# A change to a kernel

A Trainium2 kernel in Tile. Each change is traced through the code before it is run; then its result is given, and at the end why.

## The inputs

From the reference program:

~~~python
D_MODEL = 1024
BATCH = 1
SEQ = 512
DEPTH = 1
ATTN_HEADS = 8
ATTN_KV_HEADS = 2
ATTN_HEAD_DIM = 128
IDX_HEADS = 4
IDX_HEAD_DIM = 64
TOPK_MAX = 256
Q_BLOCK = 128
ROPE_THETA = 500000.0
ROPE_FRACTION = 4
SSD_EXPAND = 2
SSD_D_INNER = SSD_EXPAND * D_MODEL
SSD_HEAD_DIM = 64
SSD_HEADS = SSD_D_INNER // SSD_HEAD_DIM
SSD_GROUPS = 4
SSD_STATE = 128
SSD_CONV = 4
SSD_CHUNK = 128
SSD_CONV_CH = SSD_D_INNER + 2 * SSD_GROUPS * SSD_STATE
MEM_LEN = 256
MEM_HEADS = 4
MEM_HEAD_DIM = D_MODEL // MEM_HEADS
PEER_HEADS = 8
PEER_N_KEYS = 128
PEER_N_EXPERTS = PEER_N_KEYS * PEER_N_KEYS
PEER_KEY_DIM = 128
PEER_TOPK = 16
PEER_TOKEN_BLOCK = 128
N_BRANCHES = 2
EPS = 1e-6
IN_SPLIT_SIZES = (
    ATTN_HEADS * ATTN_HEAD_DIM,
    ATTN_KV_HEADS * ATTN_HEAD_DIM,
    ATTN_KV_HEADS * ATTN_HEAD_DIM,
    IDX_HEADS * IDX_HEAD_DIM,
    IDX_HEAD_DIM,
    IDX_HEADS,
    SSD_D_INNER,
    SSD_CONV_CH,
    SSD_HEADS,
    N_BRANCHES * D_MODEL,
)
~~~

The reference program's inputs, by name, type and shape:

~~~text
x: float32 [1, 512, 1024]
mem: float32 [1, 256, 1024]
positions: int32 [1, 512]
norm_mix_g: float32 [1, 1024]
w_in: float32 [1, 1024, 9060]
conv_w: float32 [1, 4, 1, 3072]
conv_b: float32 [1, 3072]
dt_bias: float32 [1, 32]
a_log: float32 [1, 32]
d_skip: float32 [1, 32]
ssd_norm_g: float32 [1, 2048]
w_attn_branch: float32 [1, 1024, 1024]
w_ssd_branch: float32 [1, 2048, 1024]
w_out: float32 [1, 1024, 1024]
norm_cross_g: float32 [1, 1024]
norm_mem_g: float32 [1, 1024]
w_cross_q: float32 [1, 1024, 1024]
w_cross_kv: float32 [1, 1024, 2048]
w_cross_out: float32 [1, 1024, 1024]
norm_ffn_g: float32 [1, 1024]
w_peer_q: float32 [1, 1024, 2048]
peer_sub_keys: float32 [1, 8, 2, 128, 128]
peer_u: float32 [1, 16384, 1024]
peer_v: float32 [1, 16384, 1024]
norm_final_g: float32 [1024]
~~~

## The kernel

This version passes the check below. Parts that the changes do not touch are left out, as marked.

~~~python
import math
from contextlib import ExitStack
import numpy as np
import concourse.bass as bass
import concourse.tile as tile
from concourse import mybir
from concourse._compat import with_exitstack
F32 = mybir.dt.float32
R = mybir.dt.float32r
F16 = mybir.dt.float16
BF = mybir.dt.bfloat16
I32 = mybir.dt.int32
U32 = mybir.dt.uint32
AF = mybir.ActivationFunctionType
OP = mybir.AluOpType
AX = mybir.AxisListType
PSUM = bass.MemoryType.PSUM
DRAM = bass.MemoryType.DRAM
T = 512
D = 1024
KC = 8
NEG = -1.0e38
TAKEN = -3.0e38
LIMIT = -2.0e38
EPS = 1e-6
PC = {}
# ... lines 27 to 31 left out
NPRM = _at
CC = {}
# ... lines 34 to 38 left out
NCST = _at
CH_IQ, CH_MISC, CH_K, CH_V, CH_XBC, CH_Q, CH_Z, CH_G = 0, 2, 3, 5, 7, 31, 39, 55
N_CH = 71
N_KEPT = 64
DENSE = 384
NTB = DENSE // 128
TG = 16
A8 = 8
P1G, P2G = 2, 0
NEARLY = 2
DELAY = 3
@with_exitstack
def tile_hybrid(ctx, tc, xT, memT, pos, prm, cst, win, wab, wsb, wou, wcq, wckv, wco, wpq, subk, uT, utab, vtab,
                gffn, gfin, out):
    nc = tc.nc
    V, S, G, TE, SY = nc.vector, nc.scalar, nc.gpsimd, nc.tensor, nc.sync
    const = ctx.enter_context(tc.tile_pool(name="const", bufs=1))
    dram = ctx.enter_context(tc.tile_pool(name="dram", bufs=1, space=DRAM))
    cs = const.tile([128, NCST], F32, name="cs")
    pr = const.tile([128, NPRM], F32, name="pr")
    ones = const.tile([128, 128], F32, name="ones")
    onet = const.tile([128, 1], F32, name="onet")
    zero4 = const.tile([128, 4], F32, name="zero4")
    def cc(n, w=None):
        return cs[:, CC[n]:CC[n] + (w or 128)]
    def pc(n, j=0):
        return pr[:, PC[n] + j:PC[n] + j + 1]
# ... lines 66 to 68 left out
    def split(hi, lo, src, lo_eng=None):
        S.copy(hi, src)
        return (lo_eng or V).tensor_tensor(lo, src, hi.bitcast(F32), op=OP.subtract)
    def rsqrt_small(pool, ss, n, scale):
        v = pool.tile([128, 4], F32, name="rq_v", tag="rq_v", bufs=2)[:, :n]
        yi = pool.tile([128, 4], I32, name="rq_i", tag="rq_i", bufs=2)[:, :n]
        q = pool.tile([128, 4], F32, name="rq_q", tag="rq_q", bufs=2)[:, :n]
        V.tensor_scalar(v, ss, scale, EPS, op0=OP.mult, op1=OP.add)
        V.tensor_scalar(yi, v.bitcast(I32), -0.5, 1597463007.0, op0=OP.mult, op1=OP.add)
        y = yi.bitcast(F32)
        for _ in range(3):
            V.tensor_tensor(q, y, y, op=OP.mult)
            V.scalar_tensor_tensor(q, q, -0.5, v, op0=OP.mult, op1=OP.mult)
            V.scalar_tensor_tensor(y, q, 1.5, y, op0=OP.add, op1=OP.mult)
        return y
# ... lines 84 to 88 left out
    wp = pre.enter_context(tc.tile_pool(name="wp", bufs=2))
    sl = pre.enter_context(tc.tile_pool(name="sl", bufs=6))
    pp = pre.enter_context(tc.tile_pool(name="pp", bufs=3, space=PSUM))
    def slot(name, dt=F32):
        return sl.tile([128, KC, T], dt, name=name, tag="slot")
    def psum(tag="mm", name=None):
        return pp.tile([128, 512], F32, name=name or tag, tag=tag, bufs={"mm": 3, "sm": 3, "ac": 2}[tag])
    def wtile(src, eng=None):
        raw = wp.tile([128, KC, 128], F32, name="wr", tag="wr", bufs=3)
        SY.dma_start(raw, src)
        hi = wp.tile([128, KC, 128], R, name="wh", tag="wh")
        lo = wp.tile([128, KC, 128], R, name="wl", tag="wl")
        split(hi, lo, raw, eng or G)
        return hi, lo
    def mm3(ps, w, xh, xl, n=T, m=128, first=True, last=True, late_xl=False):
        hi, lo = w
        a, b, c = (hi, xh), (hi, xl), (lo, xh)
        order = [(*p, k) for k in range(KC) for p in (a, b)] + [(*c, k) for k in range(KC)]
        if late_xl:
            order = [(*p, k) for p in (a, c, b) for k in range(KC)]
        for i, (w_, x_, k) in enumerate(order):
            TE.matmul(ps[:m, :n], w_[:, k, :m], x_[:, k, :n], start=first and i == 0,
                      stop=last and i == len(order) - 1)
    def square(src, n, eng=None):
        sq = gen("sq")[:, :n]
        if eng is None:
            S.activation(sq, src, AF.Square)
        else:
            eng.tensor_tensor(sq, src, src, op=OP.mult)
        return sq
    def sum_small(ps, sq, n, first=True, last=True):
        nb = n // 128
        if first:
            TE.matmul(ps[:, :nb], ones, zero4[:, :nb], start=True, stop=False)
        for b in range(nb):
            TE.matmul(ps[:, b:b + 1], sq[:, b * 128:(b + 1) * 128], ones[:, 0:1], start=False,
                      stop=last and b == nb - 1)
    def add_square(acc, src, n, first):
        if first:
            S.activation(acc, src, AF.Square)
        else:
            V.tensor_tensor(acc, acc, square(src, n), op=OP.add)
    def rsqrt_bc(ss, n, width):
        return bcast(rsqrt_small(const, ss[:, :n // 128], n // 128, 1.0 / width), n)
    def bcast(y, n):
        pb = psum("sm", "ps_rs")
        for b in range(n // 128):
            TE.matmul(pb[:, b * 128:(b + 1) * 128], y[:, b:b + 1].to_broadcast([128, 128]), ident,
                      start=True, stop=True)
        return pb[:, :n]
    def norm_chunk(k, src, gname, H, L, n, rs):
        t = gen("nt")[:, :n]
        V.scalar_tensor_tensor(t, src, pc(gname, k), rs, op0=OP.mult, op1=OP.mult)
        split(H[:, k, :n], L[:, k, :n], t)
    atx = ExitStack()
    at = atx.enter_context(tc.tile_pool(name="at", bufs=1))
    wkA = ExitStack()
    wk = wkA.enter_context(tc.tile_pool(name="wk", bufs=2))
    GEN = {"gen": 11}
    def gen(name, dt=F32, p=128):
        tag = name if name in GEN else "gen"
        return wk.tile([p, T], dt, name=name, tag=tag, bufs=GEN[tag])
    x_sb = slot("x_sb")
    gH, gL = slot("gH", R), slot("gL", R)
    SY.dma_start(pr, prm)
    early = []
    for k in range(KC):
        SY.dma_start(x_sb[:, k, :], xT[:, k, :])
        x_k = x_sb[:, k, :]
        if k == 1:
            early.append(wtile(win[0], V))
        S.activation(gH[:, k, :], x_k, AF.Copy, scale=pc("g_mix", k))
        V.scalar_tensor_tensor(gL[:, k, :], x_k, pc("g_mix", k), gH[:, k, :].bitcast(F32),
                               op0=OP.mult, op1=OP.subtract)
        if k == 0:
            ssx = gen("ssx")
            S.activation(ssx, x_k, AF.Square)
        else:
            G.tensor_tensor(ssx, ssx, square(x_k, T), op=OP.add)
        if k == 5:
            SY.dma_start(cs, cst)
            posi = gen("posi", I32)
            SY.dma_start(posi, bass.AP(tensor=pos.tensor, offset=pos.offset, ap=[[0, 128], [1, T]]))
    ss = psum("ac", "ss")
    early += [wtile(win[1]), wtile(win[2])]
    posf = gen("posf")
    V.tensor_copy(posf, posi)
    trig = {}
    def tables(j, nm):
        ang = gen("ang")
        kk = gen("angk")
        V.tensor_scalar(ang, posf, cs[:, CC["inv"] + j:CC["inv"] + j + 1], None, op0=OP.mult)
        V.tensor_scalar(kk, ang, 1.0 / (2 * math.pi), None, op0=OP.mult)
        V.tensor_scalar(kk, kk, 12582912.0, None, op0=OP.add)
# ... lines 183 to 186 left out
        for c in (c1, c2, c3):
            V.scalar_tensor_tensor(ang, kk, -c, ang, op0=OP.mult, op1=OP.add)
        V.tensor_scalar(ang, ang, -3.1415925, 3.1415925, op0=OP.max, op1=OP.min)
        sn = wk.tile([128, T], F32, name=f"sin_{nm}", bufs=1)
        co = wk.tile([128, T], F32, name=f"cos_{nm}", bufs=1)
        S.activation(sn, ang, AF.Sin)
        S.activation(co, ang, AF.Sin, scale=0.5)
        V.tensor_tensor(co, co, co, op=OP.mult)
        V.tensor_scalar(co, co, -2.0, 1.0, op0=OP.mult, op1=OP.add)
        trig[nm] = (co, sn)
    iq = [wk.tile([128, T], F32, name=f"iq{c}", bufs=1) for c in range(2)]
    kT = [wk.tile([128, T], F32, name=f"kT{c}", bufs=1) for c in range(2)]
    raw = []
    for c in range(4):
        if c == 3:
            early.append(wtile(win[CH_K]))
        raw.append(psum("mm", "ps_in"))
        mm3(raw[c], early[c], gH, gL)
        if c == 0:
# ... lines 206 to 214 left out
    for k in range(KC):
# ... lines 216 to 219 left out
        if k == 4:
            V.tensor_tensor(kT[0], raw[3], rs, op=OP.mult)
    tables(1, "i")
    tables(0, "q")
    def proj(ch, m=128):
        ps = psum("mm", "ps_in")
        mm3(ps, wtile(win[ch]), aH, aL, m=m)
        return ps
    def rope(ps, dst, kind, p=128):
        co, sn = trig[kind]
        if ps is not None:
            S.copy(dst[:p], ps[:p])
        t = gen("rp_t")
        blocks = [(0, 64)] if kind == "q" else [(o, o + 64) for o in range(0, p, 64)]
        for o, _ in blocks:
            V.tensor_tensor(t[o:o + 32], dst[o + 32:o + 64], sn[o + 32:o + 64], op=OP.mult)
            V.tensor_tensor(t[o + 32:o + 64], dst[o:o + 32], sn[o:o + 32], op=OP.mult)
        e = blocks[-1][1]
        V.tensor_tensor(dst[:e], dst[:e], co[:e], op=OP.mult)
        V.tensor_tensor(dst[:e], dst[:e], t[:e], op=OP.add)
    ik = wk.tile([128, T], F32, name="ik", bufs=1)
# ... lines 241 to 249 left out
    iw = wk.tile([128, 4, 4], F32, name="iw", bufs=1)
    vt = wk.tile([128, 4, 256], F32, name="vt", bufs=1)
    masks = [None] + [wk.tile([128, (b + 1) * 128], BF, name=f"mask{b}", bufs=1) for b in range(1, 4)]
    def choose():
# ... lines 254 to 257 left out
        for b in range(1, 4):
            n = (b + 1) * 128
            sc = wk.tile([128, T], F32, name="sc", tag="sc", bufs=2)
            for h in range(4):
                p0 = 64 * (h % 2)
                ps = psum("sm", "ps_ix")
                TE.matmul(ps[:, :n], iq[h // 2][p0:p0 + 64, b * 128:(b + 1) * 128], ik[p0:p0 + 64, :n],
                          start=True, stop=True)
                rl = gen("rl")
                S.activation(rl[:, :n], ps[:, :n], AF.Relu)
                if h == 0:
                    V.tensor_scalar(sc[:, :n], rl[:, :n], iw[:, b, h:h + 1], None, op0=OP.mult)
                else:
                    V.scalar_tensor_tensor(sc[:, :n], rl[:, :n], iw[:, b, h:h + 1], sc[:, :n],
                                           op0=OP.mult, op1=OP.add)
                yield
            V.tensor_tensor(sc[:, n - 128:n], sc[:, n - 128:n], cneg, op=OP.add)
            m8 = wk.tile([128, 16, 8], F32, name="m8", tag="m8", bufs=2)
            for r in range(16):
                V.max(out=m8[:, r, :], in_=sc[:, :n])
                V.match_replace(out=sc[:, :n], in_to_replace=m8[:, r, :], in_values=sc[:, :n], imm_value=TAKEN)
                yield
            V.tensor_scalar(masks[b], sc[:, :n], LIMIT, NEG, op0=OP.is_gt, op1=OP.mult)
    def steps():
        ST = at.tile([64, T], F32, name="ST")
        ab = gen("ab", p=32)
        S.activation(ab, dx, AF.Abs)
        S.activation(ab, ab, AF.Exp, scale=-1.0)
        S.activation(ab, ab, AF.Ln, bias=onet[:32])
        V.scalar_tensor_tensor(ST[0:32], dx, 0.0, ab, op0=OP.max, op1=OP.add)
        na = at.tile([32, 1], F32, name="na")
        S.activation(na, pr[:32, PC["a_log"]:PC["a_log"] + 1], AF.Exp)
        V.tensor_scalar(na, na, -1.0, None, op0=OP.mult)
        V.tensor_scalar(ST[32:64], ST[0:32], na, None, op0=OP.mult)
        yield
        ps_dt = psum("sm", "ps_dt")
        for c in range(4):
            TE.transpose(ps_dt[:, c * 64:(c + 1) * 64], ST[:, c * 128:(c + 1) * 128], ident[:64, :64])
        dtm = at.tile([128, 4, 64], F32, name="dtm")
        V.tensor_copy(dtm.rearrange("p a b -> p (a b)"), ps_dt[:, :256])
        adt = at.tile([128, 128], F32, name="adt")
        V.tensor_copy(adt.rearrange("p (a b) -> p a b", a=4), dtm[:, :, 32:64])
        yield
        ps_a = psum("sm", "ps_a")
        TE.matmul(ps_a[:, :128], tri, adt, start=True, stop=True)
        acs = at.tile([128, 4, 32], F32, name="acs")
        V.tensor_copy(acs.rearrange("p a b -> p (a b)"), ps_a[:, :128])
        one1 = at.tile([128, 128], F32, name="one1")
        V.memset(one1, 1.0)
        ps_t = psum("sm", "ps_t")
        TE.matmul(ps_t[:, :128], one1, adt, start=True, stop=True)
        dte = at.tile([128, 4, 32], F32, name="dte")
        cdec = at.tile([128, 4, 32], F32, name="cdec")
        V.tensor_tensor(dte, ps_t[:, :128].rearrange("p (a b) -> p a b", a=4), acs, op=OP.subtract)
        S.activation(dte, dte, AF.Exp)
        S.activation(cdec.rearrange("p a b -> p (a b)"), ps_t[:, :128], AF.Exp)
        yield
        ps_at = psum("sm", "ps_at")
        for c in range(4):
            TE.transpose(ps_at[:32, c * 128:(c + 1) * 128], acs[:, c, :], ident)
        acT = gen("acT", p=32)
        V.tensor_copy(acT, ps_at[:32])
        acd = dram.tile([32, T], F32, name="acd")
        SY.dma_start(acd, acT)
        made.append((dtm, acs, dte, cdec, acd))
        yield
    made = []
    stepper = steps()
    chooser = choose()
    def choose_some(n):
        for _ in range(n):
            next(chooser, None)
    for c in range(2):
        if c == 0:
            rope(None, kT[0], "q")
        else:
            rope(proj(CH_K + c), kT[c], "q")
    for c in range(2):
        ps = proj(CH_V + c)
        vT = gen("vT")
        S.copy(vT, ps)
        ps2 = psum("sm", "ps_v")
        for b in range(4):
            TE.transpose(ps2[:, b * 128:(b + 1) * 128], vT[:, b * 128:(b + 1) * 128], ident)
        S.copy(vt[:, :, c * 128:(c + 1) * 128], ps2.rearrange("p (a b) -> p a b", a=4))
    xs = [slot("xs0"), slot("xs1")]
    def xchunk(j):
        return xs[j // 8][:, j % 8, :]
    bT = [at.tile([128, T], F32, name=f"bT{g}") for g in range(4)]
    cT = [at.tile([128, T], F32, name=f"cT{g}") for g in range(4)]
    def conv(j, dst):
        ps = proj(CH_XBC + j)
        t = gen("cv")
        cw = PC["conv_w"] + 4 * j
        S.activation(t, ps, AF.Identity, bias=pc("conv_b", j), scale=pr[:, cw + 3:cw + 4])
        for k in range(1, 4):
            V.scalar_tensor_tensor(t[:, k:], ps[:, :T - k], pr[:, cw + 3 - k:cw + 4 - k], t[:, k:],
                                   op0=OP.mult, op1=OP.add)
        S.activation(dst, t, AF.Silu)
        if j:
            choose_some(3)
    zd = dram.tile([16, 128, T], F32, name="zd")
    gad = dram.tile([16, 128, T], F32, name="gad")
    def spill(ch, dst, func):
        ps = proj(ch)
        t = gen("spill")
        S.activation(t, ps, func, scale=0.5 if func == AF.Tanh else 1.0)
        S.dma_start(dst, t)
    for g in range(4):
        for j in range(4):
            conv(4 * g + j, xchunk(4 * g + j))
            spill(CH_Z + 4 * g + j, zd[4 * g + j], AF.Silu)
            if 4 * g + j:
                next(stepper, None)
        conv(16 + g, bT[g])
        conv(20 + g, cT[g])
    choose_some(100)
    dtm, acs, dte, cdec, acd = made[0]
    oH, oL = slot("oH", R), slot("oL", R)
    for h in range(8):
        kv = h // 4
        qT = gen("qT")
        rope(proj(CH_Q + h), qT, "q")
        po = psum("ac", "po")
        for b in range(4):
            n = (b + 1) * 128
            ps = psum("sm", "ps_l")
            TE.matmul(ps[:, :n], qT[:, b * 128:(b + 1) * 128], kT[kv][:, :n], start=True, stop=True)
            lg = gen("lg")
            st = wk.tile([128, 4], F32, name="st", tag="st", bufs=8)
            V.tensor_tensor_reduce(lg[:, :n], ps[:, :n], masks[b] if b else cneg, 1.0, -3.0e38, OP.add, OP.max,
                                   accum_out=st[:, 0:1])
            sc_ = 128 ** -0.5
            V.tensor_scalar(st[:, 1:2], st[:, 0:1], -sc_, None, op0=OP.mult)
            S.activation(lg[:, :n], lg[:, :n], AF.Exp, bias=st[:, 1:2], scale=sc_, accum_out=st[:, 2:3])
            V.reciprocal(st[:, 3:4], st[:, 2:3])
            V.tensor_scalar(lg[:, :n], lg[:, :n], st[:, 3:4], None, op0=OP.mult)
            pt_ps = psum("sm", "pt_ps")
            for s in range(b + 1):
                TE.transpose(pt_ps[:, s * 128:(s + 1) * 128], lg[:, s * 128:(s + 1) * 128], ident)
            pt = gen("pt")
            S.copy(pt[:, :n], pt_ps[:, :n])
            for s in range(b + 1):
                TE.matmul(po[:, b * 128:(b + 1) * 128], vt[:, s, kv * 128:(kv + 1) * 128],
                          pt[:, s * 128:(s + 1) * 128], start=s == 0, stop=s == b)
        split(oH[:, h, :], oL[:, h, :], po)
        spill(CH_G + h, gad[h], AF.Tanh)
    wkA.close()
    wkB = ExitStack()
    wk = wkB.enter_context(tc.tile_pool(name="wkb", bufs=2, reuse_waits="tile"))
    GEN.update(gen=3, z=2, th=1)
    def prep(g, c):
        cols = slice(c * 128, (c + 1) * 128)
        acb = wk.tile([128, 8, 128], F32, name="acb", tag="acb")
        SY.dma_start(acb, bass.AP(tensor=acd.tensor, offset=acd.offset + g * 8 * T + c * 128,
                                  ap=[[0, 128], [T, 8], [1, 128]]))
        ea = None
        if c > 0:
            ea = wk.tile([128, 4, 128], F32, name="ea", tag="ea")
            for u in range(2):
                SY.dma_start(ea[64 * u:64 * u + 64],
                             bass.AP(tensor=acd.tensor, offset=acd.offset + (g * 8 + u) * T + c * 128,
                                     ap=[[0, 64], [2 * T, 4], [1, 128]]))
        pcb = psum("sm", "pcb")
        TE.matmul(pcb[:, :128], bT[g][:, cols], cT[g][:, cols], start=True, stop=True)
        if c < 3:
            TE.transpose(pcb[:, 128:256], bT[g][:, cols], ident)
        px = psum("sm", "px")
        for j in range(4):
            TE.transpose(px[:, j * 128:(j + 1) * 128], xchunk(4 * g + j)[:, cols], ident)
        E = wk.tile([128, 8, 128], F32, name="E", tag="E")
        for h in range(8):
            V.tensor_scalar(E[:, h, :], acb[:, h, :], acs[:, c, g * 8 + h:g * 8 + h + 1], 0.0,
                            op0=OP.subtract, op1=OP.min)
        cbm = wk.tile([128, 128], F32, name="cbm", tag="cbm")
        V.tensor_tensor(cbm, pcb[:, :128], tri, op=OP.mult)
        S.activation(E, E, AF.Exp)
        xdt = wk.tile([128, 8, 64], F32, name="xdt", tag="xdt")
        V.tensor_tensor(xdt, px.rearrange("p (h d) -> p h d", h=8),
                        dtm[:, c, g * 8:g * 8 + 8, None].to_broadcast([128, 8, 64]), op=OP.mult)
        if c > 0:
            S.activation(ea, ea, AF.Exp)
        bt = xde = None
        if c < 3:
            bt = wk.tile([128, 128], F32, name="bt", tag="bt")
            S.copy(bt, pcb[:, 128:256])
            xde = wk.tile([128, 8, 64], F32, name="xde", tag="xde")
            G.tensor_tensor(xde, xdt, dte[:, c, g * 8:g * 8 + 8, None].to_broadcast([128, 8, 64]), op=OP.mult)
        G.tensor_tensor(E[:, :5], E[:, :5], cbm[:, None, :].to_broadcast([128, 5, 128]), op=OP.mult)
        V.tensor_tensor(E[:, 5:], E[:, 5:], cbm[:, None, :].to_broadcast([128, 3, 128]), op=OP.mult)
        return E, xdt, ea, bt, xde
    def finish(g, c, made, state):
        E, xdt, ea, bt, xde = made
        cols = slice(c * 128, (c + 1) * 128)
        yt = wk.tile([128, 4, 128], F32, name="yt", tag="yt")
        if c > 0:
            pf = psum("sm", "pf")
            for j in range(4):
                TE.matmul(pf[:, j * 128:(j + 1) * 128], state[:, j * 128:(j + 1) * 128], cT[g][:, cols],
                          start=True, stop=True)
            V.tensor_tensor(yt, pf.rearrange("p (a b) -> p a b", a=4), ea, op=OP.mult)
        ns = None
        if c < 3:
            pst = psum("ac", "pst")
            TE.matmul(pst, bt, xde.rearrange("p h d -> p (h d)"), start=True, stop=True)
            ns = wk.tile([128, 512], F32, name="state", tag="state")
            if c == 0:
                S.copy(ns, pst)
            else:
                V.tensor_tensor(ns.rearrange("p (h d) -> p h d", h=8), state.rearrange("p (h d) -> p h d", h=8),
                                cdec[:, c, g * 8:g * 8 + 8, None].to_broadcast([128, 8, 64]), op=OP.mult)
                V.tensor_tensor(ns, ns, pst, op=OP.add)
        py = psum("ac", "py")
        for j in range(4):
            for u in range(2):
                TE.matmul(py[64 * u:64 * u + 64, j * 128:(j + 1) * 128], xdt[:, 2 * j + u, :],
                          E[:, 2 * j + u, :], start=True, stop=True)
        if c > 0:
            V.tensor_tensor(yt, yt, py.rearrange("p (a b) -> p a b", a=4), op=OP.add)
        else:
            S.copy(yt, py.rearrange("p (a b) -> p a b", a=4))
        for j in range(4):
            xc = xchunk(4 * g + j)[:, cols]
            V.scalar_tensor_tensor(xc, xc, pc("d_skip", 4 * g + j), yt[:, j, :], op0=OP.mult, op1=OP.add)
        return ns
    ssy = const.tile([128, T], F32, name="ssy", tag="rsf")
    def ygate(m):
        z = gen("z")
        SY.dma_start(z, zd[m])
        y = xchunk(m)
        (V if m >= 12 else G).tensor_tensor(y, y, z, op=OP.mult)
        add_square(ssy, y, T, m == 0)
    def attn_out(m):
        th = gen("th")
        SY.dma_start(th, gad[m])
        psa = psum("mm", "psa")
        mm3(psa, wtile(wab[m]), oH, oL)
        V.scalar_tensor_tensor(t1[:, m, :], th, 1.0, psa, op0=OP.add, op1=OP.mult)
    def mem_chunk(k):
        me = wk.tile([128, 256], F32, name="me", tag="me", bufs=2)
        SY.dma_start(me, memT[:, k, :])
        return me
    todo = [(g, c) for g in range(4) for c in range(4)]
    made = prep(0, 0)
    state = None
    for i, (g, c) in enumerate(todo):
        nxt = prep(*todo[i + 1]) if i < 15 else None
        if i < 8:
            spill(CH_G + 8 + i, gad[8 + i], AF.Tanh)
        else:
            if i == 8:
# ... lines 509 to 511 left out
                ssm = at.tile([128, 256], F32, name="ssm")
# ... lines 513 to 516 left out
            if i == 12:
                ps = psum("sm", "ss_m")
                sum_small(ps, ssm, 256)
                rsm = at.tile([128, 256], F32, name="rsm")
# ... lines 521 to 523 left out
            if i >= 13:
                for k in range(3 * i - 39, min(KC, 3 * i - 36)):
                    norm_chunk(k, mem_chunk(k), "g_mem", meH, meL, 256, rsm)
        state = finish(g, c, made, state)
        made = nxt
        if g > 0:
            ygate(4 * g - 4 + c)
# ... lines 531 to 534 left out
    tp = right.enter_context(tc.tile_pool(name="tp", bufs=1, side="right", reuse_waits="tile"))
    s2 = pre.enter_context(tc.tile_pool(name="s2", bufs=2, reuse_waits="tile"))
    def slot2(name, dt=F32):
        return s2.tile([128, KC, T], dt, name=name, tag="slot2")
    wkC = ExitStack()
    wk = wkC.enter_context(tc.tile_pool(name="wkc", bufs=2, reuse_waits="tile"))
    GEN.clear()
    GEN["gen"] = 8
    yH, yL = [None, None], [None, None]
    yH[0], yL[0] = slot2("yH0", R), slot2("yL0", R)
    def ysplit(m):
        y = xchunk(m)
        hi, lo = yH[m // 8][:, m % 8, :], yL[m // 8][:, m % 8, :]
        S.activation(hi, y, AF.Copy, scale=pc("g_ssd", m))
        V.scalar_tensor_tensor(lo, y, pc("g_ssd", m), hi.bitcast(F32), op0=OP.mult, op1=OP.subtract)
    yH[1], yL[1] = slot("yH1", R), slot("yL1", R)
    kkv = slot("kkv")
    kkT = kkv[:, :, 0:256]
    def mem_kv(m):
        ps = psum("mm", "ps_kv")
        mm3(ps, wtile(wckv[m]), meH, meL, n=256)
        if m < 8:
            S.copy(kkT[:, m, :], ps[:, :256])
        else:
            vT = gen("vvT")[:, :256]
            S.copy(vT, ps[:, :256])
            ps2 = psum("sm", "ps_vv")
            for i in range(2):
                TE.transpose(ps2[:, i * 128:(i + 1) * 128], vT[:, i * 128:(i + 1) * 128], ident)
            V.tensor_copy(kkv[:, m - 8, 256:512], ps2[:, :256])
    split_order = [8, 9, 10, 11, 0, 1, 2, 3, 4, 5, 6, 7, 12, 13, 14, 15]
    for m in range(12):
        mem_kv(m)
        for _ in range(2 if m < 4 else 1):
# ... lines 569 to 572 left out
        if m == 10:
            rsy = const.tile([128, T], F32, name="rsy", tag="rsf")
            S.copy(rsy, rsqrt_bc(ps, T, 2 * D))
    mH, mL = slot("mH", R), slot("mL", R)
    for m in range(8):
        th = gen("th2")
        SY.dma_start(th, gad[8 + m])
        pss = psum("mm", "pss")
        for i in range(2):
            mm3(pss, wtile(wsb[m, i]), yH[i], yL[i], first=i == 0, last=i == 1)
        V.scalar_tensor_tensor(th, th, 1.0, rsy, op0=OP.add, op1=OP.mult)
        V.tensor_tensor(th, th, pss, op=OP.mult)
        V.tensor_tensor(th, th, t1[:, m, :], op=OP.add)
        S.activation(mH[:, m, :], th, AF.Copy, scale=0.5)
        V.scalar_tensor_tensor(mL[:, m, :], th, 0.5, mH[:, m, :].bitcast(F32), op0=OP.mult, op1=OP.subtract)
    h1 = tp.tile([128, KC, T], F32, name="h1")
    ss = psum("ac", "ss")
    sh = const.tile([128, T], F32, name="sh1", tag="rsf")
    cH, cL = slot("cH", R), slot("cL", R)
    for m in range(8):
        xr = gen("xr")
        SY.dma_start(xr, xT[:, m, :])
        ps = psum("mm", "ps_o")
        mm3(ps, wtile(wou[m]), mH, mL)
        V.tensor_tensor(h1[:, m, :], ps, xr, op=OP.add)
        S.activation(cH[:, m, :], h1[:, m, :], AF.Copy, scale=pc("g_cross", m))
        V.scalar_tensor_tensor(cL[:, m, :], h1[:, m, :], pc("g_cross", m), cH[:, m, :].bitcast(F32),
                               op0=OP.mult, op1=OP.subtract)
        if m < 7:
            add_square(sh, h1[:, m, :], T, m == 0)
        else:
            sum_small(ss, sh, T, True, False)
            sum_small(ss, square(h1[:, m, :], T), T, False, True)
    rs = wk.tile([128, T], F32, name="rs_c", bufs=1)
    S.copy(rs, rsqrt_bc(ss, T, D))
# ... lines 608 to 610 left out
    for h in range(4):
        qc = wk.tile([128, 2, T], F32, name="qc", tag="qc", bufs=2)
# ... lines 613 to 616 left out
        pt = wk.tile([128, 2, T], F32, name="ptc", tag="ptc", bufs=1)
        for b in range(4):
# ... lines 619 to 622 left out
            st = wk.tile([128, 4], F32, name="stc", tag="stc", bufs=8)
            V.tensor_reduce(st[:, 0:1], ps[:, :256], axis=AX.X, op=OP.max)
            V.tensor_scalar(st[:, 1:2], st[:, 0:1], -1.0 / 16, None, op0=OP.mult)
            p = gen("pc_")[:, :256]
            S.activation(p, ps[:, :256], AF.Exp, bias=st[:, 1:2], scale=1.0 / 16, accum_out=st[:, 2:3])
            V.reciprocal(st[:, 3:4], st[:, 2:3])
            V.tensor_scalar(p, p, st[:, 3:4], None, op0=OP.mult)
            ps2 = psum("sm", "ps_cp")
            for i in range(2):
                TE.transpose(ps2[:, i * 128:(i + 1) * 128], p[:, i * 128:(i + 1) * 128], ident)
            V.tensor_copy(pt[:, :, b * 128:(b + 1) * 128], ps2[:, :256].rearrange("p (a b) -> p a b", a=2))
            if h == 3 and b % 2 == 0:
                mem_kv(14 + b // 2)
        for i in range(2):
            ps = psum("sm", "ps_co")
            for mc in range(2):
                TE.matmul(ps, kkv[:, 2 * h + i, 256 + mc * 128:384 + mc * 128], pt[:, mc, :],
                          start=mc == 0, stop=mc == 1)
            split(xH[:, 2 * h + i, :], xL[:, 2 * h + i, :], ps)
    ss = psum("ac", "ss")
    sh = const.tile([128, T], F32, name="sh2", tag="rsf")
    for m in range(8):
        ps = psum("mm", "ps_h2")
# ... lines 646 to 649 left out
        else:
            sum_small(ss, sh, T, True, False)
            sum_small(ss, square(h1[:, m, :], T), T, False, True)
    y = rsqrt_small(const, ss[:, :4], 4, 1.0 / D)
    wkC.close()
    pre.close()
    pw = ctx.enter_context(tc.tile_pool(name="pw", bufs=1, reuse_waits="tile"))
    fH = pw.tile([128, KC, T], R, name="fH")
    fL = pw.tile([128, KC, T], R, name="fL")
    htm = pw.tile([128, 4, D], F32, name="htm")
    afg = pw.tile([128, D], F32, name="afg")
    acc = pw.tile([128, D], F32, name="acc")
    gidx = pw.tile([128, 128], I32, name="gidx")
    gwt = pw.tile([128, 128], F32, name="gwt")
    gdot = pw.tile([128, 128], F32, name="gdot")
    up = ctx.enter_context(tc.tile_pool(name="up", bufs=2, reuse_waits="tile"))
    gp = ctx.enter_context(tc.tile_pool(name="gp", bufs=7, reuse_waits="tile"))
    wd = dram.tile([DENSE // TG, 128, 128 * TG], F32, name="wd")
    gd = dram.tile([N_KEPT, 128, DENSE], F32, name="gd")
    pq = ctx.enter_context(tc.tile_pool(name="pq", bufs=3, space=PSUM, reuse_waits="tile"))
    def psum(tag="mm", name=None):
        return pq.tile([128, 512], F32, name=name or tag, tag=tag, bufs={"mm": 2, "sm": 6}[tag])
    se2 = ExitStack()
    sq = se2.enter_context(tc.tile_pool(name="sq", bufs=2, reuse_waits="tile"))
    slA, slB, slW = (sq.tile([128, 4, 128], F32, name=n, bufs=1) for n in ("slA", "slB", "slW"))
    for k in range(KC):
        h2 = h1[:, k, :]
        ps = psum("sm", "ps_h")
# ... lines 678 to 681 left out
    for k in range(KC):
        t = gp.tile([128, D], F32, name="ft", tag="gr")[:, :T]
        V.scalar_tensor_tensor(t, h1[:, k, :], pc("g_ffn", k), rsf, op0=OP.mult, op1=OP.mult)
        split(fH[:, k, :], fL[:, k, :], t, G if k % 2 else V)
    gb = gp.tile([128, D], F32, name="gb", tag="gr")
# ... lines 687 to 690 left out
    sp = se1.enter_context(tc.tile_pool(name="sp", bufs=2, side="right", reuse_waits="tile"))
    sk = sp.tile([128, 16, 128], F32, name="sk", bufs=1)
    SY.dma_start(sk, subk)
    io16 = sp.tile([128, 16], F16, name="io16", bufs=1)
    V.tensor_copy(io16, cc("iota")[:, 0:16])
    io8 = sq.tile([128, 128, 8], F16, name="io8", bufs=1)
    V.tensor_copy(io8, cc("iota")[:, :, None].to_broadcast([128, 128, 8]))
    lo_eng = [G]
    kept = [0]
    def wtile(src, tag):
        raw = up.tile([128, KC, 128], F32, name=tag + "r", tag=tag + "r")
        load = SY.dma_start(raw, src)
        if kept[0] < N_KEPT:
            last_load[0] = load
        hi = up.tile([128, KC, 128], R, name=tag + "h", tag=tag + "h")
        lo = up.tile([128, KC, 128], R, name=tag + "l", tag=tag + "l")
        lo_ = split(hi, lo, raw, lo_eng[0])
        if lo_eng[0] is G:
            last_lo[0] = lo_
        return hi, lo
    KEEP = [(a % A8) < 4 for a in range(128)]
    kept_at = [a for a in range(128) if KEEP[a]]
    last_lo, last_ml, last_load = [None], [None], [None]
    def layer1(a):
        hi, lo = wtile(uT[a], "u")
        ps = psum("mm", "ps_u")
        mm3(ps, (hi, lo), fH, fL, n=DENSE)
        g = up.tile([128, DENSE], F32, name="ga", tag="ga")
        S.activation(g, ps[:, :DENSE], AF.Gelu)
        return g
    def keep_some(n):
        for _ in range(n):
            if kept[0] < N_KEPT:
                S.dma_start(gd[kept[0]], layer1(kept_at[kept[0]]))
                kept[0] += 1
    def gather_u(k):
        r = gp.tile([128, D], F32, name="gr", tag="gr")
        G.indirect_dma_start(out=r[:], out_offset=None, in_=utab[:, :],
                             in_offset=bass.IndirectOffsetOnAxis(ap=gidx[:, k:k + 1], axis=0))
        return lambda: V.scalar_tensor_tensor(r, r, 1.0, afg, op0=OP.mult, op1=OP.mult,
                                              accum_out=gdot[:, k:k + 1])
    def gather_act(h):
        hs = slice(h * 16, (h + 1) * 16)
        S.activation(gdot[:, hs], gdot[:, hs], AF.Gelu)
        V.tensor_tensor(gwt[:, hs], gwt[:, hs], gdot[:, hs], op=OP.mult)
    def gather_v(k):
        r = gp.tile([128, D], F32, name="gr", tag="gr")
        G.indirect_dma_start(out=r[:], out_offset=None, in_=vtab[:, :],
                             in_offset=bass.IndirectOffsetOnAxis(ap=gidx[:, k:k + 1], axis=0))
        if k == 0:
            return lambda: V.tensor_scalar(acc, r, gwt[:, 0:1], None, op0=OP.mult)
        return lambda: V.scalar_tensor_tensor(acc, r, gwt[:, k:k + 1], acc, op0=OP.mult, op1=OP.add)
    gq = []
    for h in range(8):
        for k in range(16):
            gq.append((gather_u, h * 16 + k, h))
        for k in range(16):
            gq.append((gather_v, h * 16 + k, h))
    gq = gq[::-1]
    due = [[] for _ in range(DELAY)]
    def gather_some(n, heads=8):
        for f in due.pop(0):
            if last_ml[0] is None:
                f()
            else:
                with tc.issue_after(last_ml[0].ins):
                    f()
        due.append([])
        for _ in range(n):
            if gq and gq[-1][2] < heads:
                f, a, h = gq.pop()
                with tc.issue_after(last_lo[0].ins):
                    due[-1].append(f(a))
                if f is gather_u and a % 16 == 15:
                    due[-1].append(lambda: gather_act(h))
    order = [3, 0, 1, 2]
    for h in range(8):
        sS = sp.tile([128, 2, 4, 128], F32, name="sS", tag="sS")
        for p in range(2):
            ps = psum("mm", "ps_q")
            mm3(ps, wtile(wpq[2 * h + p], "u"), fH, fL, late_xl=h + p == 0)
            qy = sp.tile([128, T], F32, name="qy", tag="qy")
            S.copy(qy, ps)
            ps = psum("sm", "ps_s")
            for b in range(4):
                TE.matmul(ps[:, b * 128:(b + 1) * 128], qy[:, b * 128:(b + 1) * 128], sk[:, 2 * h + p, :],
                          start=True, stop=True)
            S.copy(sS[:, p, :, :], ps.rearrange("p (a b) -> p a b", a=4))
        tv = sp.tile([128, 4, 2, 16], F32, name="tv", tag="tv")
        ti = sp.tile([128, 4, 2, 16], U32, name="ti", tag="ti")
        cv = sp.tile([128, 4, 16], F32, name="cv", tag="cv")
        ci = sp.tile([128, 4, 16], U32, name="ci", tag="ci")
# ... lines 783 to 792 left out
        ca = sp.tile([128, 4, 64], F32, name="ca", tag="ca")
        for at_, i0, ni, nj in ((0, 0, 1, 16), (16, 1, 3, 8), (40, 4, 4, 4), (56, 8, 8, 1)):
            V.tensor_tensor(ca[:, :, at_:at_ + ni * nj].rearrange("p b (i j) -> p b i j", i=ni),
                            tv[:, :, 0, i0:i0 + ni, None].to_broadcast([128, 4, ni, nj]),
                            tv[:, :, 1, None, 0:nj].to_broadcast([128, 4, ni, nj]), op=OP.add)
        for b in order:
            c_ = ca[:, b, :]
# ... lines 800 to 804 left out
        ij = sp.tile([128, 2, 4, 16], F32, name="ij", tag="ij")
        fi, fj = ij[:, 0], ij[:, 1]
        sh = sp.tile([128, 2, 4, 16], U32, name="sh", tag="sh")
        u = sp.tile([128, 4, 16], F32, name="u", tag="u")
# ... lines 809 to 812 left out
        V.tensor_scalar(fi, u, -1.0, 0.0, op0=OP.add, op1=OP.max)
        V.scalar_tensor_tensor(u, fi, 1.0, fi, op0=OP.min, op1=OP.add)
        V.tensor_scalar(fj, fi, 4.0, 24.0, op0=OP.mult, op1=OP.add)
        V.scalar_tensor_tensor(u, u, 8.0, fj, op0=OP.mult, op1=OP.min)
        V.scalar_tensor_tensor(u, fi, 48.0, u, op0=OP.add, op1=OP.min)
        V.tensor_tensor(fj, ci, u, op=OP.subtract)
        tf = sp.tile([128, 4, 2, 16], F16, name="tf", tag="tf")
        V.tensor_copy(tf, ti)
        oh = sp.tile([128, 2, 4, 16, 16], F16, name="oh", tag="oh")
        ohf = oh.rearrange("p a b s j -> p (a b s) j")
        S.copy(ohf, ij.rearrange("p a b s -> p (a b s)")[:, :, None].to_broadcast([128, 128, 16]))
        V.tensor_tensor(ohf, ohf, io16[:, None, :].to_broadcast([128, 128, 16]), op=OP.is_equal)
        for p, sl_ in ((0, slA), (1, slB)):
            o = oh[:, p]
            V.tensor_tensor(o, o, tf[:, :, p, None, :].to_broadcast([128, 4, 16, 16]), op=OP.mult)
            for w in (8, 4, 2):
                V.tensor_tensor(o[:, :, :, 0:w], o[:, :, :, 0:w], o[:, :, :, w:2 * w], op=OP.add)
            V.tensor_tensor(sl_[:, :, h * 16:(h + 1) * 16], o[:, :, :, 0], o[:, :, :, 1], op=OP.add)
        ex = sp.tile([128, 4, 16], F32, name="ex", tag="ex")
        V.tensor_tensor(ex, cv, cv[:, :, 0:1].to_broadcast([128, 4, 16]), op=OP.subtract)
        S.activation(ex, ex, AF.Exp)
        sm = sp.tile([128, 4], F32, name="sm_", tag="sm_")
        V.tensor_reduce(sm, ex, axis=AX.X, op=OP.add)
        V.reciprocal(sm, sm)
        V.tensor_tensor(slW[:, :, h * 16:(h + 1) * 16], ex, sm[:, :, None].to_broadcast([128, 4, 16]), op=OP.mult)
        hs = slice(h * 16, (h + 1) * 16)
        V.scalar_tensor_tensor(gidx[:, hs], slA[:, 3, hs], 128.0, slB[:, 3, hs], op0=OP.mult, op1=OP.add)
        V.tensor_copy(gwt[:, hs], slW[:, 3, hs])
    se1.close()
    vp = ctx.enter_context(tc.tile_pool(name="vp", bufs=1, side="right", reuse_waits="tile"))
    def turned(b):
        eT = []
        for i, sl_ in enumerate((slA, slB, slW)):
            ps = psum("sm", "ps_e")
            TE.transpose(ps[:, :128], sl_[:, b, :], ident)
            if i < 2:
                e = sq.tile([128, 128], F16, name=f"e{i}", tag=f"e{i}")
                V.tensor_copy(e, ps[:, :128])
                eT.append(e)
            else:
                wf = sq.tile([128, 128], F32, name="wf", tag="wf")
                V.tensor_scalar(wf, ps[:, :128], 32768.0, None, op0=OP.mult)
                wh = sq.tile([128, 128], F16, name="whh", tag="whh")
                wl = sq.tile([128, 128], F16, name="wll", tag="wll")
                V.tensor_copy(wh, wf)
                V.tensor_tensor(wl, wf, wh, op=OP.subtract)
                eT += [wh, wl]
        return eT
    nxt = turned(0)
    for b in range(NTB):
        eT = nxt
        for g in range(128 // TG):
            if g == 5 and b + 1 < NTB:
                nxt = turned(b + 1)
            stg = sq.tile([128, 128, TG], F32, name="stg", tag="stg")
            for u in range(TG // 8):
                t0 = g * TG + u * 8
                def bc(i):
                    return eT[i][:, None, t0:t0 + 8].to_broadcast([128, 128, 8])
                oa = sq.tile([128, 128, 8], F16, name="oa", tag="oa", bufs=3)
                ob = sq.tile([128, 128, 8], F16, name="ob", tag="ob")
                obh = sq.tile([128, 128, 8], F16, name="obh", tag="obh", bufs=3)
                obl = sq.tile([128, 128, 8], F16, name="obl", tag="obl", bufs=3)
# ... lines 876 to 879 left out
                for q in range(2):
                    ps = psum("sm", "ps_w")
                    for i in range(4):
                        t = q * 4 + i
                        TE.matmul(ps[:, i * 128:(i + 1) * 128], obh[:, :, t], oa[:, :, t], start=True, stop=False)
                        TE.matmul(ps[:, i * 128:(i + 1) * 128], obl[:, :, t], oa[:, :, t], start=False, stop=True)
                    S.activation(stg[:, :, u * 8 + q * 4:u * 8 + q * 4 + 4].rearrange("b a t -> b t a"),
                                 ps.rearrange("b (t a) -> b t a", t=4), AF.Copy, scale=1.0 / 32768)
            S.dma_start(wd[b * (128 // TG) + g], stg.rearrange("b a t -> b (a t)"))
            keep_some(2 if b * 8 + g < NEARLY else 1)
# ... lines 890 to 892 left out
    mp = ctx.enter_context(tc.tile_pool(name="mp", bufs=2, reuse_waits="tile"))
    yo = [[psum("sm", f"yo{b}{i}") for i in range(2)] for b in range(NTB)]
    def layer2(a, g, W8):
        raw = vp.tile([128, D], F32, name="vr", tag="vr", bufs=3)
        with tc.issue_after(last_load[0].ins):
            SY.dma_start(raw, vtab[a * 128:(a + 1) * 128, :])
        vh = vp.tile([128, D], R, name="vh", tag="vh", bufs=3)
        vl = vp.tile([128, D], R, name="vl", tag="vl", bufs=3)
        last_lo[0] = split(vh, vl, raw, G)
        ai = a % A8
        mf = mp.tile([128, DENSE], F32, name="mf", tag="mf", bufs=3)
        V.tensor_tensor(mf.rearrange("p (g t) -> p g t", t=TG), g.rearrange("p (g t) -> p g t", t=TG),
                        W8[:, :, ai * TG:(ai + 1) * TG], op=OP.mult)
        mh = mp.tile([128, DENSE], R, name="mh", tag="mh", bufs=3)
        ml = mp.tile([128, DENSE], R, name="ml", tag="ml", bufs=3)
        last_ml[0] = split(mh, ml, mf)
        return mh, ml, vh, vl
    def sum_up(a, parts, blocks):
        mh, ml, vh, vl = parts
        passes = ((mh, vh), (ml, vh), (mh, vl))
        for p, (m, v) in enumerate(passes):
            for b in blocks:
                for i in range(2):
                    TE.matmul(yo[b][i], m[:, b * 128:(b + 1) * 128], v[:, i * 512:(i + 1) * 512],
                              start=a == seq[0] and p == 0, stop=a == seq[-1] and p == 2)
    def load_w(j):
        W8 = mp.tile([128, DENSE // TG, A8 * TG], F32, name="W8", tag="W8")
        SY.dma_start(W8, bass.AP(tensor=wd.tensor, offset=wd.offset + j * A8 * TG,
                                 ap=[[128 * TG, 128], [128 * 128 * TG, DENSE // TG], [1, A8 * TG]]))
        n = sum(KEEP[j * A8:(j + 1) * A8])
        gk = mp.tile([128, 4, DENSE], F32, name="gk", tag="gk")
        SY.dma_start(gk[:, :n], bass.AP(tensor=gd.tensor, offset=gd.offset + sum(KEEP[:j * A8]) * 128 * DENSE,
                                        ap=[[DENSE, 128], [128 * DENSE, n], [1, DENSE]]))
        return W8, gk
    gf = mp.tile([128, D], F32, name="gf", bufs=1)
    SY.dma_start(gf, gfin)
    def block_out(b, parts):
        st = mp.tile([128, 2], F32, name="stf", tag="stf")
        j = gp.tile([128, D], F32, name="gj", tag="gr")
        for i in range(2):
            hb = htm[:, b, i * 512:(i + 1) * 512]
            V.tensor_tensor(hb, hb, parts[i], op=OP.add)
            S.activation(j[:, i * 512:(i + 1) * 512], hb, AF.Square, accum_out=st[:, i:i + 1])
        V.tensor_tensor(st[:, 0:1], st[:, 0:1], st[:, 1:2], op=OP.add)
        y = rsqrt_small(const, st[:, 0:1], 1, 1.0 / D)
        if b < NTB - 1:
            hb = htm[:, b, :]
            G.tensor_tensor(hb, hb, gf, op=OP.mult)
            S.activation(hb, hb, AF.Copy, scale=y)
            SY.dma_start(out[b * 128:(b + 1) * 128, :], hb)
            return
# ... lines 944 to 963 left out
    final = []
    for i, a in enumerate(seq):
        if a // A8 not in loaded:
            loaded[a // A8] = load_w(a // A8)
# ... lines 968 to 979 left out
        else:
            final.append((a, parts))
        gather_some(int(credit))
        credit -= int(credit)
# ... lines 984 to 1005 left out
def _wt(w):
    k, m = w.shape
    return w.reshape(k // 128, 128, m // 128, 128).transpose(2, 1, 0, 3)
def kernel(**inputs):
# ... lines 1010 to 1016 left out
    def heads(i, d):
        h = d // 8
        at = list(range(0, h)) + list(range(2 * h, 32 + h)) + list(range(h, 2 * h)) + list(range(32 + h, d))
        p = part(i)
        return p.reshape(D, -1, d)[:, :, at].reshape(p.shape)
    win = np.concatenate([heads(3, 64), heads(4, 64), part(8), part(5), np.zeros((D, 28), w.dtype),
                          heads(1, 128), part(2), part(7), heads(0, 128), part(6), part(9)], axis=1)
    prm = np.zeros((128, NPRM), np.float32)
    def put(name, a):
        a = np.asarray(a)
        prm[:a.shape[0], PC[name]:PC[name] + a.shape[1]] = a
# ... lines 1028 to 1062 left out
    for n, a in arrays.items():
        a = np.ascontiguousarray(a)
        feed[n] = a
        args.append(nc.dram_tensor(n, a.shape, mybir.dt.from_np(a.dtype), kind="ExternalInput").ap())
    args.append(nc.dram_tensor("out", (T, D), F32, kind="ExternalOutput").ap())
# ... lines 1068 to 1072 left out
~~~

## The check

Each version is built for the chip and then run in the instruction-level simulator with its race detector on. The run must end, and the outputs must be finite and agree with the reference within bounds. A version can fail by a data race, a semaphore race, a deadlock, NaN or inf, wrong values, a read of memory that it has not written, or a refusal by the build. The simulator fills memory that was never written with NaN and refuses most reads of bytes that still belong to an earlier tile. Tile gives a tile its slot at its first write; tiles of one tag take their slots in the order in which the code first writes them, while other ready work may be reordered; a deadlock over slots is found when the kernel is built.

## Change 1, to the kernel above

~~~diff
--- before.py
+++ after.py
@@ -144,7 +144,7 @@
     at = atx.enter_context(tc.tile_pool(name="at", bufs=1))
     wkA = ExitStack()
     wk = wkA.enter_context(tc.tile_pool(name="wk", bufs=2))
-    GEN = {"gen": 11}
+    GEN = {"gen": 12}
     def gen(name, dt=F32, p=128):
         tag = name if name in GEN else "gen"
         return wk.tile([p, T], dt, name=name, tag=tag, bufs=GEN[tag])
@@ -302,6 +302,8 @@
         TE.matmul(ps_a[:, :128], tri, adt, start=True, stop=True)
         acs = at.tile([128, 4, 32], F32, name="acs")
         V.tensor_copy(acs.rearrange("p a b -> p (a b)"), ps_a[:, :128])
+        nacs = at.tile([128, 4, 32], F32, name="nacs")
+        V.tensor_scalar(nacs.rearrange("p a b -> p (a b)"), ps_a[:, :128], -1.0, None, op0=OP.mult)
         one1 = at.tile([128, 128], F32, name="one1")
         V.memset(one1, 1.0)
         ps_t = psum("sm", "ps_t")
@@ -319,7 +321,7 @@
         V.tensor_copy(acT, ps_at[:32])
         acd = dram.tile([32, T], F32, name="acd")
         SY.dma_start(acd, acT)
-        made.append((dtm, acs, dte, cdec, acd))
+        made.append((dtm, nacs, dte, cdec, acd))
         yield
     made = []
     stepper = steps()
@@ -372,36 +374,53 @@
         conv(16 + g, bT[g])
         conv(20 + g, cT[g])
     choose_some(100)
-    dtm, acs, dte, cdec, acd = made[0]
+    dtm, nacs, dte, cdec, acd = made[0]
     oH, oL = slot("oH", R), slot("oL", R)
-    for h in range(8):
-        kv = h // 4
+    att_scale = 128 ** -0.5
+    def q_head(h):
         qT = gen("qT")
         rope(proj(CH_Q + h), qT, "q")
-        po = psum("ac", "po")
+        return qT
+    def scores(h, qT):
+        rows = []
         for b in range(4):
             n = (b + 1) * 128
             ps = psum("sm", "ps_l")
-            TE.matmul(ps[:, :n], qT[:, b * 128:(b + 1) * 128], kT[kv][:, :n], start=True, stop=True)
+            TE.matmul(ps[:, :n], qT[:, b * 128:(b + 1) * 128], kT[h // 4][:, :n], start=True, stop=True)
             lg = gen("lg")
             st = wk.tile([128, 4], F32, name="st", tag="st", bufs=8)
             V.tensor_tensor_reduce(lg[:, :n], ps[:, :n], masks[b] if b else cneg, 1.0, -3.0e38, OP.add, OP.max,
                                    accum_out=st[:, 0:1])
-            sc_ = 128 ** -0.5
-            V.tensor_scalar(st[:, 1:2], st[:, 0:1], -sc_, None, op0=OP.mult)
-            S.activation(lg[:, :n], lg[:, :n], AF.Exp, bias=st[:, 1:2], scale=sc_, accum_out=st[:, 2:3])
+            V.tensor_scalar(st[:, 1:2], st[:, 0:1], -att_scale, None, op0=OP.mult)
+            S.activation(lg[:, :n], lg[:, :n], AF.Exp, bias=st[:, 1:2], scale=att_scale, accum_out=st[:, 2:3])
+            rows.append((n, lg, st))
+        for n, lg, st in rows:
             V.reciprocal(st[:, 3:4], st[:, 2:3])
             V.tensor_scalar(lg[:, :n], lg[:, :n], st[:, 3:4], None, op0=OP.mult)
+        return rows
+    def turn(rows):
+        pts = []
+        for n, lg, _ in rows:
             pt_ps = psum("sm", "pt_ps")
-            for s in range(b + 1):
+            for s in range(n // 128):
                 TE.transpose(pt_ps[:, s * 128:(s + 1) * 128], lg[:, s * 128:(s + 1) * 128], ident)
             pt = gen("pt")
             S.copy(pt[:, :n], pt_ps[:, :n])
+            pts.append(pt)
+        return pts
+    qT = q_head(0)
+    for h in range(8):
+        rows = scores(h, qT)
+        if h < 7:
+            qT = q_head(h + 1)
+        pts = turn(rows)
+        spill(CH_G + h, gad[h], AF.Tanh)
+        po = psum("ac", "po")
+        for b, pt in enumerate(pts):
             for s in range(b + 1):
-                TE.matmul(po[:, b * 128:(b + 1) * 128], vt[:, s, kv * 128:(kv + 1) * 128],
+                TE.matmul(po[:, b * 128:(b + 1) * 128], vt[:, s, (h // 4) * 128:(h // 4 + 1) * 128],
                           pt[:, s * 128:(s + 1) * 128], start=s == 0, stop=s == b)
         split(oH[:, h, :], oL[:, h, :], po)
-        spill(CH_G + h, gad[h], AF.Tanh)
     wkA.close()
     wkB = ExitStack()
     wk = wkB.enter_context(tc.tile_pool(name="wkb", bufs=2, reuse_waits="tile"))
@@ -427,11 +446,9 @@
             TE.transpose(px[:, j * 128:(j + 1) * 128], xchunk(4 * g + j)[:, cols], ident)
         E = wk.tile([128, 8, 128], F32, name="E", tag="E")
         for h in range(8):
-            V.tensor_scalar(E[:, h, :], acb[:, h, :], acs[:, c, g * 8 + h:g * 8 + h + 1], 0.0,
-                            op0=OP.subtract, op1=OP.min)
+            S.activation(E[:, h, :], acb[:, h, :], AF.Exp, bias=nacs[:, c, g * 8 + h:g * 8 + h + 1])
         cbm = wk.tile([128, 128], F32, name="cbm", tag="cbm")
         V.tensor_tensor(cbm, pcb[:, :128], tri, op=OP.mult)
-        S.activation(E, E, AF.Exp)
         xdt = wk.tile([128, 8, 64], F32, name="xdt", tag="xdt")
         V.tensor_tensor(xdt, px.rearrange("p (h d) -> p h d", h=8),
                         dtm[:, c, g * 8:g * 8 + 8, None].to_broadcast([128, 8, 64]), op=OP.mult)
@@ -443,8 +460,7 @@
             S.copy(bt, pcb[:, 128:256])
             xde = wk.tile([128, 8, 64], F32, name="xde", tag="xde")
             G.tensor_tensor(xde, xdt, dte[:, c, g * 8:g * 8 + 8, None].to_broadcast([128, 8, 64]), op=OP.mult)
-        G.tensor_tensor(E[:, :5], E[:, :5], cbm[:, None, :].to_broadcast([128, 5, 128]), op=OP.mult)
-        V.tensor_tensor(E[:, 5:], E[:, 5:], cbm[:, None, :].to_broadcast([128, 3, 128]), op=OP.mult)
+        V.scalar_tensor_tensor(E, E, 1.0, cbm[:, None, :].to_broadcast([128, 8, 128]), op0=OP.min, op1=OP.mult)
         return E, xdt, ea, bt, xde
     def finish(g, c, made, state):
         E, xdt, ea, bt, xde = made
~~~

### Trace

1. Hunks in order.
   - `GEN = {"gen": 12}`: one more `[128, 512]` F32 slot, 2048 bytes per partition, in pool `wk`.
   - `nacs` in pool `at`: `[128, 4, 32]` F32, 512 bytes, written by VectorE from PSUM tile `ps_a`.
   - `made` carries `nacs` in place of `acs`; the unpack follows.
   - Attention is split into `q_head`, `scores`, `turn` and a loop. Tags: `gen`, `st` (8 bufs), PSUM `sm`, `mm`, `ac`. The next head's projection moves ahead of `turn`; `spill` moves ahead of the `po` matmuls.
   - `prep`: eight VectorE subtract-and-min instructions plus one `Exp` become eight `Exp` activations with `bias=nacs[...]`.
   - `prep`: the GpSimd and VectorE products become one `V.scalar_tensor_tensor(E, E, 1.0, cbm..., op0=OP.min, op1=OP.mult)`.

2. Space. Do 2560 extra bytes fit while `wkA` is open?
   - `sl`: 6 x 16384 = 98304. `wp`: 7 x 4096 = 28672.
   - `wk` printed, before: gen 22528, four trig 8192, iq and kT 8192, ik 2048, iw 64, vt 4096, masks 2304, sc 4096, m8 1024, st 256; 52800.
   - `at` printed: ST 2048, dtm 1024, five 512-byte tiles 2560, bT and cT 16384, ssm and rsm 2048, na 32; 24096.
   - `const` without `cs` and `pr`: ones 512, rsf 2048, about 256 small.
   - The sum is about 206700, against about 212992 usable by the Trainium skill's SBUF page. `cs` and `pr` have widths in left-out lines; four 128-wide constants and some 190 parameters would be near 2.8 KB. That leaves some 3.4 KB for 2560. It fits on the printed lines with little room; left-out lines could hold more, so a space refusal stays a small possibility.

3. `nacs`. Who writes it before the first read? `V.tensor_scalar(nacs..., ps_a[:, :128], -1.0, None, op0=OP.mult)` writes all 128 columns in `steps()`, before `made.append((dtm, nacs, dte, cdec, acd))`. VectorE may read one PSUM operand, and the output is SBUF. `ps_a` is still held, since its release depends on all accessors. Inside `steps`, `acs` is still written and read for `dte` and the transposes. `prep` no longer reads the outer `acs`. Columns `g * 8 + h` run 0 to 31. Written, in range, legal.

4. Slots of `gen` in attention. Per head the first writes are lg0..3, next qT, rp_t, pt0..3, spill: 11 tiles. Number them so that lg0(h) is 11h+2, qT(h+1) 11h+6, pt0 11h+8 and spill 11h+12. Can a tile wait on one released only later? Suppose that the 12 slots are taken in turn:
   - h=0: twelve tiles, from qT(0) through spill(0) less one, take fresh slots; spill(0) at 12 reuses qT(0), read last in `scores(0)`.
   - h=3: lg0 (35) follows 23, spill(1); lg1 (36) follows 24, lg0(2), released by `turn`; qT(4) (39) follows 27, lg3(2); rp_t (40) follows 28, qT(3), read in `scores(3)` just before; pt0 (41) follows 29, rp_t; pt1 (42) follows 30, pt0(2), read by the earlier `po`; spill (45) follows 33, pt3(2).
   - h=7: no next qT or rp_t, so fewer allocations.
   Every predecessor's last reader is earlier in code order, so no slot cycle.

5. `st`, PSUM and names. Four `st` tiles per head with 8 slots: head h reuses head h-2, whose `V.tensor_scalar(lg..., st[:, 3:4]...)` is done in its own `scores`. `ps_l` and `pt_ps` each have a reader within their iteration, so four pass through three `sm` slots. `proj` holds one `mm` at a time. `po` is taken after `turn` and read by `split`. Groups per block b still run one after another: `start=s == 0, stop=s == b`. Clearing the bank's bits leaves finished columns intact, as the skill's PSUM page says of bits and data. Total banks 3+3+2 = 8, unchanged.
   `lg` is normalised in `scores` before `turn` transposes it; `kT[h // 4]` and the `vt` columns use the current h. `qT = q_head(h + 1)` is bound after `scores(h, qT)` used the old one. Values hold.

6. The fused product. `E` is in SBUF, `cbm[:, None, :].to_broadcast([128, 8, 128])` is SBUF too, and it runs in place at identical addresses with a start at partition 0. For finite d, min(exp(d), 1) * cbm equals exp(min(d, 0)) * cbm. The removed GpSimd half leaves no stale region: all eight heads are covered. Legal, same meaning.

7. The removed clamp. What does `S.activation(E[:, h, :], acb[:, h, :], AF.Exp, bias=nacs[...])` see? Partition s holds -acs[s], column t holds acs[t]. `acs` is the product of `tri` with `adt`, a running sum down a chunk, and `adt` is `ST[0:32]` (softplus, positive) times `na = -exp(a_log)`, negative. So acs falls with t. For t >= s the argument is at most 0. For t < s, the half that `cbm = pcb * tri` zeroes, it is the sum of |A|*dt from t+1 to s: up to 127 terms, at s=127, t=0.
   Formerly `op1=OP.min` with 0.0 capped it before the exponential; now the cap comes after.

8. Does it pass fp32's limit, about 88.7? That needs |A|*dt averaging about 0.7 over 127 positions in any one of 32 heads and four chunks. With a_log near 0 and a pre-softplus value near 0, dt is about 0.69 and the sum is already about 88; any |A| of a few exceeds it. Input magnitudes are not printed, so this is probable, not proven. The Trainium skill does not say which value a finite argument past the table's range yields; inf is the fp32 value.

9. Does an inf reach an output? min(inf, 1) is 1 and 1 * 0 is 0, so `E` ends finite and the matmul with `xdt` is clean. The outputs are unaffected. The inf exists only in `E` between the activation and the VectorE instruction. In the printed code every other `Exp` argument is non-positive apart from the single `a_log` one, and masks use -1.0e38, not -inf: finite throughout. Here a non-finite intermediate becomes likely, and inf on the way is one of the failures considered.

10. Weighing. Slots, PSUM, names and values close. Open are the narrow space sum and the unclamped exponential. The latter depends on the inputs and on whether an inf that is consumed harmlessly counts; it is the riskiest new access and would be met at the first `prep`. If the inf is tolerated, `op0=OP.min` closes it and the version passes. The forecast leans slightly to a non-finite intermediate being reported.

Verdict before the run: it produces NaN or inf (chance of passing: 46 in 100).

### Result

The version produced NaN or inf.

~~~text
NonfiniteError: dt.float32@acb_3356_set:[[1024, 128], [1, 128]]_acted has 121 nonfinite elements, 0.738525390625%
~~~

## Trying a fix

Steps 7 to 9 found this fault. The message's `acb` view `[[1024, 128], [1, 128]]` is one head of `acb` entering the unclamped `Exp`; 121 of its 16384 results, 0.7385 percent, overflow. A repair must cap each argument at 0 before `Exp`; `op0=OP.min` comes too late.

~~~diff
--- before.py
+++ after.py
@@ -447,5 +447,7 @@
         E = wk.tile([128, 8, 128], F32, name="E", tag="E")
         for h in range(8):
-            S.activation(E[:, h, :], acb[:, h, :], AF.Exp, bias=nacs[:, c, g * 8 + h:g * 8 + h + 1])
+            S.activation(E[:, h, :], acb[:, h, :], AF.Identity, bias=nacs[:, c, g * 8 + h:g * 8 + h + 1])
+        V.tensor_scalar(E, E, 0.0, None, op0=OP.min)
+        S.activation(E, E, AF.Exp)
         cbm = wk.tile([128, 128], F32, name="cbm", tag="cbm")
         V.tensor_tensor(cbm, pcb[:, :128], tri, op=OP.mult)
~~~

The eight biased activations now write only finite differences, one VectorE instruction caps them at 0, and `Exp` then yields values up to about 1. All three stages cover the whole of `E` in place, so no tile, slot or byte is added. The later `min` with 1.0 is harmless. The remaining risk is a second fault behind the first, in the state pass or later, where the run had not arrived; the changed order there is small. Chance of passing: 90 in 100.

The patched version passed the check.

The run confirms that capping before `Exp` removes the fault and that nothing hidden behind it fails; the patched version was not run on a chip. The patch is a cure. It gives up the fusion of bias and `Exp`, with one VectorE pass and a separate `Exp` over `E`. "must cap each argument at 0" is too strong: with `op0=OP.min` kept, a cap below about 88.7 that is not negative would do. "All three stages cover the whole of `E` in place" is wrong for the first: the `Identity` activations write `E` from `acb`, and only the cap and the `Exp` run in place.

## Why change 1 failed

The deciding rule comes from the message: a nonfinite activation result is refused even if later code discards it. Before the change, `op0=OP.subtract, op1=OP.min` with 0.0 kept every argument of this `Exp` at or below 0, also in the half that `tri` zeroes. A chip makes no such check, and the outputs there would likely be right (not run): where `Exp` gives inf, min(inf, 1) is 1, and `tri` should zero it.

The trace in hindsight. Steps 7 and 8 decided it. Step 9 correctly kept the inf off the outputs; the result settles its doubt, since an intermediate inf counts.

Step 8 passes over a rule of the Trainium skill's page on ScalarE activation tables: a finite argument at or above a function's high threshold takes the high saturation cubic. What that cubic gives for `Exp` was not needed here.

Step 4 is false in "take fresh slots": the `gen` tag had already served `ang`, `cv`, `spill` and others, so each of the twelve follows an earlier tile. Its indices 35 to 45 recount correctly.

Step 2's figures add up to 206688, but its widths of `cs` and `pr` were guessed; the failing version reached a nonfinite check, so space closed. Step 7 rested on the left-out definition of `tri`, step 8 on unprinted input magnitudes. The patched version's pass bears out the values, slots and PSUM use of the rearranged attention in the simulator.

To carry over. When a clamp is moved from the argument of an `Exp` to its result, bound the raw argument over every entry, including those that a mask later zeroes, because this check refuses a nonfinite activation result even when it is discarded.
